# A change to a kernel

A Trainium2 kernel in raw Bass. Each change is traced through the code before it is run; then its result is given, and at the end why.

## The inputs

From the reference program:

~~~python
D_MODEL = 1024
BATCH = 1
SEQ = 256
DEPTH = 1
CHUNK = 64
Q_BLOCK = 128
SSM_WIDTH = D_MODEL // 2
SSM_GROUP = 16
SSM_GROUPS = SSM_WIDTH // SSM_GROUP
SSM_STATE = 64
ATT_HEADS = 4
ATT_SUB_DIM = 64
ATT_V_DIM = 2 * ATT_SUB_DIM
ATT_QK_WIDTH = ATT_HEADS * 2 * ATT_SUB_DIM
ATT_V_WIDTH = ATT_HEADS * ATT_V_DIM
IN_WIDTH = SSM_WIDTH + 2 * ATT_QK_WIDTH + ATT_V_WIDTH + 2 * D_MODEL
N_EXPERTS = 32
TOP_K = 4
D_EXPERT = D_MODEL
SWIGLU_ALPHA = 1.702
SWIGLU_LIMIT = 7.0
MOE_BLOCK = 256
RMS_EPS = 1e-6
kernel_name = "hybrid_s5_diffattn_moe_block"
~~~

The reference program's inputs, by name, type and shape:

~~~text
x: float32 [1, 256, 1024]
norm1_g: float32 [1, 1024]
w_in: float32 [1, 1024, 4096]
b_gate: float32 [1, 2048]
ssm_a_re: float32 [1, 32, 64]
ssm_a_im: float32 [1, 32, 64]
ssm_log_dt: float32 [1, 32]
ssm_b_re: float32 [1, 32, 64, 16]
ssm_b_im: float32 [1, 32, 64, 16]
ssm_c_re: float32 [1, 32, 16, 64]
ssm_c_im: float32 [1, 32, 16, 64]
ssm_d: float32 [1, 512]
ssm_w_glu: float32 [1, 512, 512]
ssm_b_glu: float32 [1, 512]
q_norm_g: float32 [1, 64]
k_norm_g: float32 [1, 64]
lambda_q1: float32 [1, 64]
lambda_k1: float32 [1, 64]
lambda_q2: float32 [1, 64]
lambda_k2: float32 [1, 64]
subln_g: float32 [1, 128]
w_proj_ssm: float32 [1, 512, 1024]
w_proj_att: float32 [1, 512, 1024]
w_out: float32 [1, 1024, 1024]
norm2_g: float32 [1, 1024]
w_router: float32 [1, 1024, 32]
b_router: float32 [1, 32]
w_up: float32 [1, 32, 1024, 2048]
b_up: float32 [1, 32, 2048]
w_down: float32 [1, 32, 1024, 1024]
b_down: float32 [1, 32, 1024]
~~~

## The kernel

This version passes the check below. Parts that the changes do not touch are left out, as marked.

~~~python
import math
from contextlib import ExitStack
import concourse.bass as bass
from concourse import mybir
ALU = mybir.AluOpType
ACT = mybir.ActivationFunctionType
F32 = mybir.dt.float32
I32 = mybir.dt.int32
U32 = mybir.dt.uint32
AX = mybir.AxisListType.X
P = 128
D = 1024
TOK = 256
TT = TOK // P
KT = D // P
G, PS, H = 32, 64, 16
GG = G // 2
S = G * H
L = P // H
NC = TOK // L
HEADS, SUB = 4, 64
AW = HEADS * 2 * SUB
WIN = S + 3 * AW + 2 * D
CHUNK = 64
E, TOPK = 32, 4
SLOTS = 64
EXTRA = TOK * TOPK // (SLOTS + 1)
TURN = E // 2
ALPHA, LIMIT, EPS = 1.702, 7.0, 1e-6
LAMBDA_INIT = 0.8 - 0.6 * math.exp(0.0)
BIG = 1e30
ROUND = 1.5 * 2.0 ** 23
# ... lines 33 to 35 left out
PIECE = 256
PIECES = 25
LC = 3 * E
RING = 3
SEMS = """diag scale_ps ident a_in c_in b_in vec_in d_in lam_in dve_step pool_step x_sq x_var x_rs xn xT_ps xT dt aT_in
# ... lines 41 to 47 left out
def mixer_and_experts(nc, a, out):
    ctx = ExitStack()
    with ctx:
        KB = 256
        arena = ctx.enter_context(nc.sbuf_tensor("arena", [P, 207 * KB], F32))
        u_dram = nc.dram_tensor("u_scratch", (TOK, S), F32, kind="Internal").ap()
        table_dram = nc.dram_tensor("table_scratch", (P, 3), I32, kind="Internal").ap()
        def at(kb, *dims):
            n = 1
            for d in dims:
                n *= d
            o = int(kb * KB)
            v = arena[:, o:o + n]
            names = "abcd"[:len(dims)]
            if len(dims) > 1:
                v = v.rearrange(f"p ({' '.join(names)}) -> p {' '.join(names)}",
                                **{k: d for k, d in zip(names, dims)})
            return v
        UT, DT = KT // 2, KT // 4
        SHARED = UT - 2
        ORDER = (SHARED, *range(SHARED), SHARED + 1)
        ORDER_0 = (0, 2, 1, 3)
        ORDER_LAST = (*range(SHARED, UT), *range(SHARED))
# ... lines 71 to 73 left out
        CW = 9 * H
        CR = at(0, GG, 2, CW)
        CI = at(18, GG, 2, CW)
        WR = at(36, GG, P)
        WI = at(44, GG, P)
        KK = at(36, 4, 2, P)
        WIN_M = at(52, GG, 2, P)
        MM = at(68, G, P)
        tA = at(68, GG, 9, H)
        tB = at(172, GG, 9, H)
        U = at(84, 8, 4, NC)
# ... lines 85 to 90 left out
        hx = at(96, TT, D)
# ... lines 92 to 113 left out
        mixT = at(144, KT, TOK)
# ... lines 115 to 135 left out
        small = at(205.0625, 496)
        def sm(o, *dims):
            n = 1
            for d in dims:
                n *= d
            v = small[:, o:o + n]
            names = "abc"[:len(dims)]
            if len(dims) > 1:
                v = v.rearrange(f"p ({' '.join(names)}) -> p {' '.join(names)}",
                                **{k: d for k, d in zip(names, dims)})
            return v
        g1 = sm(0, KT)
        bgate = sm(8, 16)
        bglu = sm(24, 4)
        xs = sm(28, TT)
        xs2 = sm(290 + 160, TT, 2)
        xr = sm(30, TT)
        iop = sm(32, 1)
        lamv = sm(33, 8)
        subg = sm(41, 1)
        qg = sm(42, 1)
        kg = sm(43, 1)
        dts = sm(44, 2)
        pa = sm(48, 4, GG)
        tr = sm(112, 6, GG)
        mg = sm(208, 2, GG)
        qv = sm(240, 2, TT, 8)
        smx = sm(272, 2, 2)
        nmx = sm(276, 2, 2)
        rsum = sm(280, 2, 2)
        rinv = sm(284, 2, 2)
        warm = sm(288, 1)
        hv = sm(454, TT)
        hrs = sm(456, TT)
        g2 = sm(458, KT)
        g2_rows = sm(466, KT)
        e8r, e8i = sm(290, GG), sm(306, GG)
        cfr, cfi = sm(322, GG), sm(338, GG)
        t16 = [sm(354 + 16 * i, GG) for i in range(6)]
        natA = at(158, 4, P)
        lamrow = at(198, 4, SUB)
        hT = at(152, KT, P)
        def part(tile, n):
            return tile.rearrange("p (r n j) -> p n r j", r=4, n=2)[:, n]
        bup = at(156, 512)
        bsel = at(158, SLOTS)
        bdn = at(194, 512)
        xg = at(192, KT, SLOTS)
        glu_t = at(136, 4 * P)
# ... lines 185 to 206 left out
        before = at(204.5, E)
        tabf = at(204.625, 16)
        gwT = at(148, TOK)
        h_junk = at(198, 512)
# ... lines 211 to 215 left out
        B = [ctx.enter_context(nc.psum_tensor(f"bank{i}", [P, 512], F32)) for i in range(8)]
        s = {n: ctx.enter_context(nc.semaphore(n)) for n in SEMS}
        x_in = [ctx.enter_context(nc.semaphore(f"x{t}_in")) for t in range(TT)]
        last_in = ctx.enter_context(nc.semaphore("last_piece_in"))
        slot_in = [ctx.enter_context(nc.semaphore(f"slot{i}_in")) for i in range(RING)]
        up_in = [[ctx.enter_context(nc.semaphore(f"up{i}_in")) for i in range(UT)]] * 2
        up_in[1] = up_in[0][:SHARED] + [ctx.enter_context(nc.semaphore(f"up{i}_in_odd")) for i in range(SHARED, UT)]
        dn_in = [[ctx.enter_context(nc.semaphore(f"dn{i}_in_{parity}")) for i in range(DT)]
                 for parity in ("even", "odd")]
        piece_used = ctx.enter_context(nc.semaphore("piece_used"))
        bup_in = ctx.enter_context(nc.semaphore("bup_in"))
        def slot_of(i):
            return last_piece if i == PIECES - 1 else stream[i % RING]
        def halves(i):
            return slot_of(i).rearrange("p a b -> p (a b)").rearrange("p (k n) -> p k n", k=4)
        def piece(i):
# ... lines 232 to 255 left out
        def pv(i):
            return stream[i % RING].rearrange("p a b -> p (a b)").rearrange("p (q n) -> p q n", q=4)
        w_up, w_dn, b_up = a["w_up"][0], a["w_down"][0], a["b_up"][0]
        pairs = [(gg, g2) for gg in range(GG) for g2 in range(2)]
        def probs(u, sub):
            return prob[:, u % 2, :].rearrange("p (s k) -> p s k", s=2)[:, sub, 0:P * (u % 2 + 1)]
        block = ctx.enter_context(nc.Block())
        @block.sync
        def _(sp):
            def load_up_tile(b, e, parity, j):
                sp.dma_start(up_w[parity][j],
                             w_up[bass.ds(e, 1), 2 * P * j:2 * P * (j + 1), :]
                             .rearrange("o (p r) (h n) -> p (o r) h n", r=2, h=2)).then_inc(up_in[parity][j], 16)
            def load_dn(b, e, parity, j):
                sp.dma_start(dn_w[parity][j],
                             w_dn[bass.ds(e, 1), 4 * P * j:4 * P * (j + 1), :]
                             .rearrange("o (p r) n -> p (o r) n", p=P)).then_inc(dn_in[parity][j], 16)
            for t in range(TT):
                sp.dma_start(hx[:, t, :], a["x"][0, P * t:P * t + P, :]).then_inc(x_in[t], 16)
            for dst, src in piece(0):
                sp.dma_start(dst, src).then_inc(slot_in[0], 16)
# ... lines 277 to 331 left out
                    sp.wait_ge(s["yT_ps"], 2)
                for k in ups_after.get(i, ()):
                    load_up_tile(0, 0, 0, k)
                for j in downs_after.get(i, ()):
                    load_dn(0, 0, 0, j)
            sp.wait_ge(s["mixed"], 4)
            load_up_tile(1, 1, 1, SHARED + 1)
            load_dn(1, 1, 1, 0)
            sp.wait_ge(s["out_ps"], 3)
            for q in range(4):
                sp.dma_start(bup[E * q:E * q + E], b_up[:, 512 * q:512 * q + 512]).then_inc(bup_in, 16)
            load_dn(1, 1, 1, 1)
            sp.wait_ge(s["out_ps"], 4)
            load_up_tile(1, 1, 1, SHARED)
            def load_up(b, e, parity, order=ORDER):
                for k in range(SHARED):
                    sp.wait_ge(s["up_used"], UT * b - UT + order.index(k) + 1)
                    load_up_tile(b, e, parity, k)
            def load_ahead(b, e, parity):
                sp.wait_ge(s["up_used"], UT * b - UT)
                for k in range(SHARED, UT):
                    load_up_tile(b, e, parity, k)
            def load_downs(b, e, parity):
                for j in range(DT):
                    sp.wait_ge(s["dn_used"], DT * b - 2 * DT + j + 1)
                    load_dn(b, e, parity, j)
            def expert_of(b):
                return sp.value_load(table_row[0:1, bass.ds(3 * b, 1)], min_val=0, max_val=E - 1)
            for r in range(2):
                if r == 0:
                    sp.wait_ge(s["row_used"], 1)
                else:
                    sp.wait_ge(s["up_used"], 1)
                sp.dma_start(up_w[1][0][:, r], w_up[1, 0:2 * P, :].rearrange("(p r) (h n) -> r p h n", r=2, h=2)[r])\
                    .then_inc(up_in[1][0], 16)
            for nth, j in enumerate(ORDER_0[1:]):
                sp.wait_ge(s["up_used"], nth + 2)
                if j < SHARED:
                    load_up_tile(1, 1, 1, j)
                else:
                    load_up_tile(2, 2, 0, j)
            load_downs(2, 2, 0)
# ... lines 374 to 399 left out
            for t in range(TT):
                for n in range(2):
                    sp.wait_ge(s["fin"], 2 * t + n + 1)
                    sp.dma_start(out[0, P * t:P * t + P, 512 * n:512 * n + 512],
                                 hx[:, t, 512 * n:512 * n + 512]).then_inc(s["fin_out"], 16)
            sp.wait_ge(s["fin_out"], 64)
        @block.gpsimd
        def _(pool):
            steps = [0]
            def link(ins):
                steps[0] += 1
                ins.then_inc(s["pool_step"], 1)
                pool.wait_ge(s["pool_step"], steps[0])
# ... lines 413 to 489 left out
        def _(pe):
            def piece_arrived(i):
                if i == PIECES - 1:
                    pe.wait_ge(last_in, 16)
                    return
                pe.wait_ge(slot_in[i % RING], 16 * sum(len(piece(j)) for j in range(i % RING, i + 1, RING)))
            def transposes(jobs):
                for dst, src in jobs:
                    last = pe.transpose(dst, src, ident[0:src.shape[0], 0:src.shape[0]])
                return last
# ... lines 500 to 507 left out
            def z_piece(i, tokens, bank, t):
                piece_arrived(i)
                for k in range(4):
                    last = pe.matmul(B[bank][:, :], tokens[:, 4 * (i % 2) + k, P * t:P * t + P],
                                     halves(i)[:, k, :], start=(i % 2 == 0 and k == 0),
                                     stop=(i % 2 == 1 and k == 3))
                if t == TT - 1:
                    last.then_inc(piece_used, 1)
# ... lines 516 to 536 left out
            def gate_tile(n):
                i = 8 + n // 2
                piece_arrived(i)
                if n < 2:
                    pe.wait_ge(s["u_sb"], n + 1)
                else:
                    pe.wait_ge(s["gate_sb"], n - 1)
                for k in range(KT):
                    last = pe.matmul(B[n % 2][:, 0:TOK], slot_of(i)[:, k, P * (n % 2):P * (n % 2) + P],
                                     xnT[:, k, :], start=(k == 0), stop=(k == KT - 1))
                last.then_inc(s["gate_ps"] if n % 2 == 0 else piece_used, 1)
            for n in (0, 1):
                gate_tile(n)
# ... lines 550 to 557 left out
            def turn_qk(src, after):
                for t in range(TT):
                    if after:
                        pe.wait_ge(s["qkT"], t + 1)
                    transposes([(B[2 + t][:, P * h:P * h + P], src[:, t, P * h:P * h + P])
                                for h in range(HEADS)]).then_inc(s["qkT_ps"], 1)
# ... lines 564 to 603 left out
                    def o(q):
                        return B[6 + slot // 2][32 * q:32 * q + 32, 256 * (slot % 2):256 * (slot % 2) + 256]
# ... lines 606 to 618 left out
            def turn_y():
                pe.wait_ge(s["y_sb"], 4)
                for t in range(L):
                    last = transposes([(B[6 + t // 4][:, P * (t % 4):P * (t % 4) + P],
                                        Y_sb[:, t].rearrange("p a b h -> p (a b h)"))])
                    if t % 4 == 3:
                        last.then_inc(s["yT_ps"], 1)
            units = [(h, t) for h in range(HEADS) for t in range(TT)]
            def scores(u):
                h, t = units[u]
                if u < 2:
                    pe.wait_ge(s["qkT"], 4)
                else:
                    pe.wait_ge(s["w_sb"], u - 1)
                for sub in range(2):
                    last = pe.matmul(B[2 + u % 2][:, TOK * sub:TOK * sub + P * (t + 1)],
                                     qz[:, sub, h, P * t:P * t + P], kz[:, sub, h, 0:P * (t + 1)],
                                     start=True, stop=True)
                last.then_inc(s["score"], 1)
            def turn_w(u):
                h, t = units[u]
                pe.wait_ge(s["wt"], u + 1)
                transposes([(B[2 + u % 2][:, P * j:P * j + P], wmix[:, u % 2, P * j:P * j + P])
                            for j in range(t + 1)]).then_inc(s["w_ps"], 1)
            def values(u):
                h, t = units[u]
                pe.wait_ge(s["w_sb"], u + 1)
                if u == 0:
                    pe.wait_ge(s["s_prev"], 1)
                for j in range(t + 1):
                    last = pe.matmul(B[4 + h // 2][:, TOK * (h % 2) + P * t:TOK * (h % 2) + P * t + P],
                                     v_tm[:, j, P * h:P * h + P], wTs[:, u % 2, j, :],
                                     start=(j == 0), stop=(j == t))
                last.then_inc(s["oT_ps"], 1)
            def glu():
                pe.wait_ge(s["wg"], 1)
                pe.wait_ge(s["yT"], 2)
                for q2 in range(4):
                    for q in range(4):
                        last = pe.matmul(B[q2 // 2][:, TOK * (q2 % 2):TOK * (q2 % 2) + TOK],
                                         wg[:, q, q2, :],
                                         yT[:, q, :], start=(q == 0), stop=(q == 3))
                    if q2 == 1:
                        last.then_inc(s["glu_ps"], 1)
                last.then_inc(piece_used, 1)
# ... lines 664 to 685 left out
            for n in range(KT):
# ... lines 687 to 698 left out
                if n % 4 == 3:
                    last.then_inc(piece_used, 1)
                elif n % 2 == 1:
                    last.then_inc(s["ps_ssm"], 1)
            pe.wait_ge(s["oT"], 1)
            for n in range(KT):
# ... lines 705 to 710 left out
                if n % 4 == 3:
                    last.then_inc(piece_used, 1)
                elif n % 2 == 1:
                    last.then_inc(s["ps_att"], 1)
            pe.wait_ge(s["mixed"], 4)
            def up_bias(b, banks=(0, 1)):
                pe.wait_ge(bup_in, 64)
                pe.wait_ge(s["bsel"], b + 1)
                for n in banks:
                    for h in range(2):
                        rows = slice(E * (2 * h + n), E * (2 * h + n) + E)
                        last = pe.matmul(B[n][64 * h:64 * h + 64, :], bsel[rows, :], bup[rows, :],
                                         start=True, stop=False, skip_group_check=True)
                if banks[-1] == 1:
                    last.then_inc(s["bup_used"], 1)
            def turn_h(t, half):
                pe.wait_ge(s["h"], 2 * t + half + 1)
                if t == 1:
                    pe.wait_ge(s["hT"], half + 1)
                transposes([(B[4 + half][:, P * k:P * k + P],
                             hx[:, t, P * (4 * half + k):P * (4 * half + k) + P]) for k in range(4)])\
                    .then_inc(s["hT_ps"], 1)
            def logits(t, half):
                pe.wait_ge(s["wr_g"], 1)
                pe.wait_ge(s["hT"], 2 * t + half + 1)
                for k in range(4 * half, 4 * half + 4):
                    last = pe.matmul(B[6 + t][:, 0:LC], hT[:, k, :], wr[:, k, :],
                                     start=(k == 0), stop=(k == KT - 1))
                if half == 1:
                    last.then_inc(s["lg_ps"], 1)
            def ranks(t):
                o = B[6]
                pe.wait_ge(s["routed"], t + 1)
                if t == 0:
                    pe.matmul(o[:, E:2 * E], ones, R1[:, 0:E], start=True, stop=False, skip_group_check=True)
                    pe.matmul(o[:, 0:E], ltri, R1[:, 0:E], start=False, stop=True, skip_group_check=True)\
                        .then_inc(s["rk_ps"], 1)
                else:
                    pe.matmul(o[:, E:2 * E], ltri, R1[:, E:], start=False, stop=True, skip_group_check=True)\
                        .then_inc(s["rk_ps"], 1)
            def counts():
                for u in range(TT):
                    last = pe.matmul(B[7][:, 0:E], ones, R1[:, E * u:E * u + E], start=(u == 0), stop=(u == 1),
                                     skip_group_check=True)
                last.then_inc(s["rk_ps"], 1)
            for t in range(TT):
                for i in range(21, PIECES):
                    piece_arrived(i)
                    c = i - 21
                    for k in range(4):
                        last = pe.matmul(B[2 * t + c // 2][:, :], mixT[:, 4 * (c % 2) + k, P * t:P * t + P],
                                         halves(i)[:, k, :], start=(c % 2 == 0 and k == 0),
                                         stop=(c % 2 == 1 and k == 3))
                    if c % 2 == 1:
                        last.then_inc(s["out_ps"], 1)
                    if t == 1 and c == 0:
                        turn_h(0, 0)
                        turn_h(0, 1)
                    elif t == 1 and c == 1:
                        logits(0, 0)
                        logits(0, 1)
                    elif t == 1 and c == 2:
                        turn_h(1, 0)
                        ranks(0)
            def gather_first(t):
                pe.wait_ge(s["sel"], t + 1)
                for j in range(2):
                    for n in range(2):
                        last = pe.matmul(B[2 + j][64 * n:64 * n + 64, 0:256], selg[:, t, :],
                                         hx[:, t, 512 * n + 256 * j:512 * n + 256 * j + 256],
                                         start=(t == 0), stop=(t == TT - 1), skip_group_check=True)
                    if t == TT - 1:
                        last.then_inc(s["first_rows"], 1)
            def turn_first(j):
                pe.wait_ge(s["row_right"] if j else s["row_left"], 1)
                transposes([(B[2 + j][:, P * r:P * r + P], xrow[:, P * (2 * j + r):P * (2 * j + r) + P])
                            for r in range(2)]).then_inc(s["xg_ps"], 1)
            def dense():
                pe.matmul(B[5][:, 0:256], ident, hx[:, 0, 0:256], start=True, stop=True, skip_group_check=True)
            logits(1, 0)
            turn_h(1, 1)
            gather_first(0)
            logits(1, 1)
            up_bias(0)
            dense()
            ranks(1)
            dense()
            def gather(nth):
                pe.wait_ge(s["sel"], nth + 1)
                for t in range(TT):
                    for n in range(2):
                        last = pe.matmul(B[2][64 * n:64 * n + 64, :], selg[:, t, :],
                                         hx[:, t, 512 * n:512 * n + 512], start=(t == 0), stop=(t == TT - 1),
                                         skip_group_check=True)
                last.then_inc(s["xr_ps"], 1)
            def turn_rows(nth):
                pe.wait_ge(s["xrow"], nth - 1)
                transposes([(B[2][:, P * j:P * j + P], xrow[:, P * j:P * j + P]) for j in range(4)])\
                    .then_inc(s["xg_ps"], 1)
            def scatter(last=False):
                for t in range(TT):
                    for n in range(2):
                        r = slice(64 * n, 64 * n + 64)
                        product = pe.matmul(B[4 + 2 * t + n][:, :], swT[r, t, :], y_s[r, :], start=False,
                                            stop=last, skip_group_check=True)
                        if last:
                            product.then_inc(s["summed"], 1)
            def turn_weights():
                pe.wait_ge(s["gw"], 1)
                transposes([(B[3][0:2 * E, P * t:P * t + P], gw[:, t].rearrange("p n e -> p (n e)")) for t in range(TT)]).then_inc(s["gT_ps"], 1)
            def weighted_biases():
                pe.wait_ge(s["gT"], 1)
                pe.wait_ge(s["bd_in"], 32)
                for t in range(TT):
                    for n in range(2):
                        rows = slice(E * n, E * n + E)
                        pe.matmul(B[4 + 2 * t + n][:, :], gwT[rows, P * t:P * t + P], bdn[rows, :],
                                  start=True, stop=False, skip_group_check=True)
            def expert_block(b, parity, first=False, last_block=False):
                pe.wait_ge(s["xg"], 1 if first else b + 2)
                order = ORDER_0 if first else ORDER_LAST if last_block else ORDER
                for j in order:
                    if first and j == 1:
                        pe.wait_ge(s["xg"], 2)
                    if j < SHARED:
                        pe.wait_ge(up_in[parity][j], 16 * b + (32 if j == 0 and not first else 16))
                    else:
                        pe.wait_ge(up_in[parity][j], 8 * b + (8 if parity else 16))
                    by_row = [(r, n) for r in range(2) for n in range(2)]
                    by_bank = [(r, n) for n in range(2) for r in range(2)]
# ... lines 841 to 872 left out
                for k in range(KT):
                    if k % 4 == 0:
                        pe.wait_ge(dn_in[parity][k // 4], 8 * b + (8 if parity else 16))
                    for n in range(2):
                        last = pe.matmul(B[3][64 * n:64 * n + 64, :], actT[:, k % 4, k // 4, :],
# ... lines 878 to 898 left out
        def _(act):
# ... lines 900 to 914 left out
            act.wait_ge(s["scale_ps"], 1)
            act.activation(x_scale, B[7][:, 0:TOK], ACT.Copy).then_inc(s["x_rs"], 1)
            act.wait_ge(s["trig"], 1)
            act.activation(mg[:, 0, :], pa[:, 2, :], ACT.Exp)
# ... lines 919 to 922 left out
            for t in range(TT):
                act.wait_ge(piece_used, 2)
                act.activation(u_tm[:, t, :], B[t][:, :], ACT.Copy, scale=xr[:, t:t + 1]).then_inc(s["u_sb"], 1)
            act.wait_ge(s["lam_e"], 1)
            act.activation(lamv[:, 0:2], lamv[:, 2:4], ACT.Exp).then_inc(s["lam_n"], 1)
# ... lines 928 to 933 left out
            for t in range(TT):
                act.activation(v_tm[:, t, :], B[6 + t][:, :], ACT.Copy).then_inc(s["v_sb"], 1)
            act.wait_ge(s["qk_var"], 1)
            act.activation(qv, qv, ACT.Sqrt).then_inc(s["qk_rs"], 1)
            act.wait_ge(s["vec_in"], 16 * 10)
            def gate(n):
                if n % 2 == 0:
                    act.wait_ge(s["gate_ps"], n // 2 + 1)
                else:
                    act.wait_ge(piece_used, 9 + n // 2)
                act.activation(gates[:, n, :], B[n % 2][:, 0:TOK],
                               ACT.Sigmoid, bias=bgate[:, n:n + 1]).then_inc(s["gate_sb"], 1)
            for n in range(2):
                gate(n)
            for f in range(8):
                act.wait_ge(s["wT_ps"], f + 1)
                act.activation(WIN_M[:, 2 * f:2 * f + 2].rearrange("p a b c -> p (a b c)"),
                               B[4 + f % 4][:, :], ACT.Copy).then_inc(s["wT_sb"], 1)
            act.wait_ge(s["u_back"], 64)
            act.activation(uc2.rearrange("p r s h -> p s r h"), uc.rearrange("p s (r h) -> p s r h", h=H),
                           ACT.Copy).then_inc(s["u_turn"], 1)
            for f in range(2):
                act.wait_ge(s["kk_ps"], f + 1)
                act.activation(KK[:, 2 * f:2 * f + 2].rearrange("p a b c -> p (a b c)"),
                               B[4 + f][:, :], ACT.Copy).then_inc(s["kk_sb"], 1)
            for m in range(2):
                act.wait_ge(s["U_ps"], m + 1)
                act.activation(U[:, 4 * m:4 * m + 4].rearrange("p a b c -> p (a b c)"),
                               B[6 + m][:, :], ACT.Copy).then_inc(s["U_sb"], 1)
            for m in range(2):
                act.wait_ge(s["st_ps"], m + 1)
                act.activation(S_sb[:, 2 * m:2 * m + 2].rearrange("p a b c -> p (a b c)"),
                               B[6 + m][:, :], ACT.Copy).then_inc(s["st_sb"], 1)
            for n in (2, 3, 4):
                gate(n)
            def chunk_outputs():
                for m in range(2):
                    act.wait_ge(s["y_ps"], m + 1)
                    for i in range(2):
                        act.activation(Y_sb[:, :, 2 * m + i].rearrange("p t g h -> p g t h"),
                                       B[6 + m][:, 256 * i:256 * i + 256]
                                       .rearrange("p (g t h) -> p g t h", g=2, h=H),
                                       ACT.Copy).then_inc(s["y_sb"], 1)
            def gelu_squares():
                for m in range(2):
                    act.wait_ge(s["yT_ps"], m + 1)
                    act.wait_ge(s["qkT_ps"], 4)
                    act.activation(ge1[:, 4 * m:4 * m + 4].rearrange("p a b c -> p (a b c)"),
                                   B[6 + m][:, :], ACT.Square).then_inc(s["gelu_sq"], 1)
            def softmax(u):
                t = u % 2
                act.wait_ge(s["smax"], u + 1)
                if u >= 2:
                    act.wait_ge(s["wt"], u - 1)
                for sub in range(2):
                    act.activation(probs(u, sub), B[2 + u % 2][:, TOK * sub:TOK * sub + P * (t + 1)], ACT.Exp,
                                   bias=nmx[:, u % 2, sub:sub + 1], scale=SUB ** -0.5,
                                   accum_out=rsum[:, u % 2, sub:sub + 1]).then_inc(s["prob"], 1)
            def turned(u):
                t = u % 2
                act.wait_ge(s["w_ps"], u + 1)
                if u >= 2:
                    act.wait_ge(s["oT_ps"], u - 1)
                act.activation(wTs[:, u % 2, 0:t + 1, :].rearrange("p a b -> p (a b)"),
                               B[2 + u % 2][:, 0:P * (t + 1)], ACT.Copy).then_inc(s["w_sb"], 1)
            def turned_w_glu():
                act.wait_ge(s["y_ps"], 2)
                act.wait_ge(slot_in[16 % RING], 16 * sum(len(piece(j)) for j in range(16 % RING, 17, RING)))
                for q in range(4):
                    last = act.activation(wg[:, q].rearrange("p c (t r) -> p c t r", t=4),
                                          pv(16)[:, q, :].rearrange("p (t c r) -> p c t r", t=4, c=4), ACT.Copy)
                last.then_inc(s["wg"], 1)
            def gelu_sigmoid():
                for m in range(2):
                    act.wait_ge(s["gelu_w"], m + 1)
                    act.activation(ge2[:, 4 * m:4 * m + 4].rearrange("p a b c -> p (a b c)"),
                                   ge1[:, 4 * m:4 * m + 4].rearrange("p a b c -> p (a b c)"),
                                   ACT.Sigmoid, scale=2 * math.sqrt(2 / math.pi)).then_inc(s["gelu_s"], 1)
            def squares(m):
                act.wait_ge(s["oT_ps"], 4 * m + 4)
                act.wait_ge(s["s_prev"], 1)
                act.activation(o2[:, 2 * m:2 * m + 2, :].rearrange("p a b -> p (a b)"), B[4 + m][:, :],
                               ACT.Square).then_inc(s["o_sq"], 1)
            def glu_sigmoid():
                for q in range(4):
                    if q == 0:
                        act.wait_ge(s["glu_ps"], 1)
                    if q == 2:
                        act.wait_ge(piece_used, 17)
                    act.activation(yg[:, q, :], B[q // 2][:, TOK * (q % 2):TOK * (q % 2) + TOK],
                                   ACT.Sigmoid, bias=bglu[:, q:q + 1]).then_inc(s["glu_s"], 1)
            for h in range(HEADS):
# ... lines 1026 to 1037 left out
                if h == 1:
                    chunk_outputs()
                elif h == 2:
                    gelu_squares()
            gelu_sigmoid()
# ... lines 1043 to 1045 left out
            act.activation(o_rs, o_rs, ACT.Sqrt).then_inc(s["o_rs"], 1)
            def h_square(t, half):
                act.wait_ge(s["h"], 2 * t + half + 1)
                if t + half > 0:
                    act.wait_ge(s["h_sq"], 2 * t + half)
                act.activation(h_junk, hx[:, t, 512 * half:512 * half + 512],
                               ACT.Square, accum_out=xs2[:, t, half:half + 1]).then_inc(s["h_sq"], 1)
            def h_turned(t, half):
                act.wait_ge(s["hT_ps"], 2 * t + half + 1)
                if t == 1:
                    act.wait_ge(s["lg_ps"], 1)
                act.activation(hT[:, 4 * half:4 * half + 4, :],
                               B[4 + half][:, :].rearrange("p (k n) -> p k n", k=4),
                               ACT.Copy).then_inc(s["hT"], 1)
            def h_scale(t):
                act.wait_ge(s["h_var"], t + 1)
                act.activation(hrs[:, t:t + 1], hv[:, t:t + 1], ACT.Sqrt).then_inc(s["h_rs"], 1)
            h_square(0, 0)
            h_square(0, 1)
            h_scale(0)
            h_turned(0, 0)
            h_turned(0, 1)
            h_square(1, 0)
            h_turned(1, 0)
            h_square(1, 1)
            h_turned(1, 1)
            h_scale(1)
            act.wait_ge(s["first_rows"], 1)
            act.activation(xrow.rearrange("q (j r p) -> q j r p", j=2, r=2)[:, 0],
                           B[2][:, 0:256].rearrange("q (p r) -> q r p", r=2), ACT.Copy).then_inc(s["row_left"], 1)
            act.wait_ge(s["top_e"], 1)
            for t in range(TT):
                act.activation(top_w[:, t, 0:TOPK], top_v[:, t, 0:TOPK], ACT.Exp,
                               bias=xs[:, t:t + 1], accum_out=xr[:, t:t + 1]).then_inc(s["top_x"], 1)
            def gathered_rows(nth):
                act.wait_ge(s["xr_ps"], nth - 1)
                act.activation(xrow.rearrange("q (j r p) -> q j r p", j=2, r=2),
                               B[2][:, :].rearrange("q (j p r) -> q j r p", j=2, r=2), ACT.Copy).then_inc(s["xrow"], 1)
            def expert_block(b, last_block=False):
                for n in range(2):
                    act.wait_ge(s["glu_sb"], 2 * b + n + 1)
                    act.activation(part(sig_t, n), part(glu_t, n), ACT.Sigmoid, scale=ALPHA).then_inc(s["sig"], 1)
                act.wait_ge(s["swt_ps"], b + 1)
                act.activation(swT.rearrange("p a b -> p (a b)"), B[3][:, 0:2 * P], ACT.Copy)\
                    .then_inc(s["swT"], 1)
                if not last_block:
                    gathered_rows(b + 2)
                act.wait_ge(s["aT2_ps"], b + 1)
                act.activation(actT.rearrange("p a b c -> p (a b c)"), B[3][:, :], ACT.Copy)\
                    .then_inc(s["aT2"], 1)
                act.wait_ge(s["dn_used"], DT * b + DT)
                act.activation(y_s, B[3][:, :], ACT.Copy).then_inc(s["ysb"], 1)
            act.wait_ge(s["loop_z"], 1)
            expert_block(0)
# ... lines 1100 to 1106 left out
        def _(dve):
            steps = [0]
            def link(ins):
                steps[0] += 1
                ins.then_inc(s["dve_step"], 1)
                dve.wait_ge(s["dve_step"], steps[0])
            TTo, TS, STT = dve.tensor_tensor, dve.tensor_scalar, dve.scalar_tensor_tensor
            def turned(t, half):
                dve.wait_ge(s["xT_ps"], 2 * t + half + 1)
                TTo(xT[:, 4 * half:4 * half + 4, P * t:P * t + P],
                    B[2 * t + half][:, :].rearrange("p (k n) -> p k n", k=4),
                    g1[:, 4 * half:4 * half + 4].unsqueeze(2).to_broadcast([P, 4, P]), ALU.mult)\
                    .then_inc(s["xT"], 1)
# ... lines 1120 to 1171 left out
            def per_pair(v, n):
                return v.unsqueeze(2).to_broadcast([P, GG, n])
# ... lines 1174 to 1203 left out
            def four(v, n, e):
                return v.unsqueeze(2).to_broadcast([P, GG, n, H]) if e else \
                    v.unsqueeze(3).to_broadcast([P, GG, n, H])
# ... lines 1207 to 1310 left out
            def rows_of(e):
                TS(bsel, ones[:, 0:SLOTS], e_rows[:, bass.ds(e, 1)], None, ALU.mult).then_inc(s["bsel"], 1)
            def row_max(u):
                t = u % 2
                dve.wait_ge(s["score"], u + 1)
                if u >= 2:
                    dve.wait_ge(s["prob"], 2 * (u - 1))
                link(dve.tensor_reduce(smx[:, u % 2, :], B[2 + u % 2][:, :].rearrange("p (s k) -> p s k", s=2)
                                       [:, :, 0:P * (t + 1)], AX, ALU.max))
                TS(nmx[:, u % 2, :], smx[:, u % 2, :], -SUB ** -0.5, None, ALU.mult).then_inc(s["smax"], 1)
            def difference(u):
                t = u % 2
                dve.wait_ge(s["prob"], 2 * u + 2)
                link(dve.reciprocal(rinv[:, u % 2, :], rsum[:, u % 2, :]))
                link(TTo(rinv[:, u % 2, 1:2], rinv[:, u % 2, 1:2], lamv[:, 4:5], ALU.mult))
                if u >= 2:
                    dve.wait_ge(s["w_ps"], u - 1)
                wu = wmix[:, u % 2, 0:P * (t + 1)]
                link(TS(wu, probs(u, 1), rinv[:, u % 2, 1:2], None, ALU.mult))
                STT(wu, probs(u, 0), rinv[:, u % 2, 0:1], wu, ALU.mult, ALU.add).then_inc(s["wt"], 1)
# ... lines 1331 to 1366 left out
            gf = gates.rearrange("p n t -> p (n t)")
            mf = mixT.rearrange("p n t -> p (n t)")
            for f in range(4):
                if f % 2 == 0:
                    dve.wait_ge(s["ps_ssm"], f // 2 + 1)
                else:
                    dve.wait_ge(piece_used, 18 + f // 2)
                last = TTo(mf[:, 512 * f:512 * f + 512], B[f][:, :], gf[:, 512 * f:512 * f + 512], ALU.mult)
            link(last)
            for f in range(4):
                if f % 2 == 0:
                    dve.wait_ge(s["ps_att"], f // 2 + 1)
                else:
                    dve.wait_ge(piece_used, 20 + f // 2)
                m = mtmp[:, f % 2, :]
                link(TTo(m, B[4 + f][:, :], gf[:, 2048 + 512 * f:2048 + 512 * f + 512], ALU.mult))
                TTo(mf[:, 512 * f:512 * f + 512], mf[:, 512 * f:512 * f + 512], m, ALU.add)\
                    .then_inc(s["mixed"], 1)
            dve.wait_ge(s["mixed"], 4)
            rows_of(0)
            dve.wait_ge(s["wr_in"], 64)
            TTo(wr[:, :, 0:E], wr[:, :, 0:E], g2.unsqueeze(2).to_broadcast([P, KT, E]), ALU.mult)\
                .then_inc(s["wr_g"], 1)
            def h_add(t, n):
                dve.wait_ge(s["out_ps"], 2 * t + n + 1)
                TTo(hx[:, t, 512 * n:512 * n + 512], hx[:, t, 512 * n:512 * n + 512],
                    B[2 * t + n][:, :], ALU.add).then_inc(s["h"], 1)
            def h_variance(t):
                v = hv[:, t:t + 1]
                dve.wait_ge(s["h_sq"], 2 * t + 2)
                link(TTo(v, xs2[:, t, 0:1], xs2[:, t, 1:2], ALU.add))
                link(TS(v, v, 1.0 / D, EPS, ALU.mult, ALU.add))
                dve.reciprocal(v, v).then_inc(s["h_var"], 1)
            def best_of(t):
                dve.wait_ge(s["lg_ps"], t + 1)
                dve.wait_ge(s["h_rs"], t + 1)
                link(STT(lg[:, t, :], B[6 + t][:, 0:E], hrs[:, t:t + 1], brb, ALU.mult, ALU.add))
                link(dve.max(top_v[:, t, :], lg[:, t, :]))
                link(dve.max_index(top_i[:, t, :], top_v[:, t, :], lg[:, t, :]))
                link(TTo(one_k[:, t], iota_e.unsqueeze(2).to_broadcast([P, E, TOPK]),
                         top_i[:, t, 0:TOPK].unsqueeze(1).to_broadcast([P, E, TOPK]), ALU.is_equal))
                dve.tensor_reduce(R1[:, E * t:E * t + E], one_k[:, t], AX, ALU.add).then_inc(s["routed"], 1)
            h_add(0, 0)
            h_add(0, 1)
            h_variance(0)
            h_add(1, 0)
            def ranked(t):
                dve.wait_ge(s["rk_ps"], t + 1)
                STT(rank[:, t], B[6][:, E * t:E * t + E], 1.0, R1[:, E * t:E * t + E], ALU.add, ALU.mult)\
                    .then_inc(s["rank"], 1)
                dve.wait_ge(s["rank"], t + 1)
                TS(selg[:, t, :], iota[:, 0:SLOTS], rank[:, t, 0:1], hrs[:, t:t + 1], ALU.is_equal, ALU.mult)\
                    .then_inc(s["sel"], 1)
            best_of(0)
            ranked(0)
            h_add(1, 1)
            h_variance(1)
            best_of(1)
            ranked(1)
            TS(xs, top_v[:, :, 0], -1.0, None, ALU.mult).then_inc(s["top_e"], 1)
            def one_hot(dst, e, first, weighted):
                copies = 2 if weighted else 1
                for t in range(TT):
                    last = TS(dst[:, t, :].rearrange("p (d n) -> p d n", d=copies),
                              iota[:, bass.ds(first, SLOTS)].unsqueeze(1).to_broadcast([P, copies, SLOTS]),
                              rank[:, t, bass.ds(e, 1)],
                              gw[:, t, 0, bass.ds(e, 1)] if weighted else hrs[:, t:t + 1],
                              ALU.is_equal, ALU.mult)
                return last
            def gathered(nth):
                dve.wait_ge(s["xg_ps"], nth + 1)
                TTo(xg.rearrange("p (n j) c -> p j n c", n=2),
                    B[2][:, :].rearrange("p (j n c) -> p j n c", j=4, n=2),
                    g2_rows.rearrange("p (n j) -> p j n", n=2).unsqueeze(3).to_broadcast([P, 4, 2, SLOTS]),
                    ALU.mult).then_inc(s["xg"], 1)
            def expert_block(b, this, after):
                if this is None:
                    dve.wait_ge(s["xg_ps"], 2)
                else:
                    dve.wait_ge(s["xr_ps"], b)
                if this is not None:
                    one_hot(selw, *this, True).then_inc(s["dsel"], 1)
                if after is not None:
                    one_hot(selg, *after, False).then_inc(s["sel"], 1)
                    dve.wait_ge(s["bup_used"], b + 1)
                    rows_of(after[0])
# ... lines 1453 to 1526 left out
            def entry(b):
                return [dve.value_load(table_row[0:1, bass.ds(3 * b + n, 1)], min_val=0, max_val=m)
                        for n, m in ((0, E - 1), (1, 4 * SLOTS))]
# ... lines 1530 to 1537 left out
_INS = ["x", "norm1_g", "w_in", "b_gate", "ssm_a_re", "ssm_a_im", "ssm_log_dt", "ssm_b_re", "ssm_b_im",
# ... lines 1539 to 1541 left out
def kernel(**inputs):
# ... lines 1543 to 1547 left out
    for name in _INS:
        v = np.ascontiguousarray(inputs[name])
        arrays[f"in_{name}"] = v
        aps[name] = nc.dram_tensor(f"in_{name}", v.shape, mybir.dt.from_np(v.dtype), kind="ExternalInput").ap()
    out = nc.dram_tensor("out_y", (1, TOK, D), F32, kind="ExternalOutput").ap()
# ... lines 1553 to 1556 left out
~~~

## The check

Each version is built for the chip and then run in the instruction-level simulator with its race detector on. The run must end, and the outputs must be finite and agree with the reference within bounds. A version can fail by a data race, a semaphore race, a deadlock, NaN or inf, wrong values, a read of memory that it has not written, or a refusal by the build. The simulator fills memory that was never written with NaN and refuses most reads of bytes that still belong to an earlier tile. The race detector takes semaphore waits and drains, with what follows from them, as order. Queue order serves between TensorE's matmuls and transposes, except in the row-tile case below; on another engine it does not order a compute instruction's write after an earlier compute instruction's read, whatever the distance. It also counts as data races, when nothing orders them, two engines on one PSUM bank and 32-partition quadrant, reads included; two matmuls from different row tiles of one tiling mode into one bank and quadrant; and two Pool instructions in which different Q7 cores both read or both write the same 16 partitions, the cores being counted from each operand's start partition. A wait on an engine's compute instruction covers its earlier compute instructions. Most reads of SBUF or PSUM bytes last written under another tensor's name are refused, padding included.

## Change 1, to the kernel above

~~~diff
--- before.py
+++ after.py
@@ -169,6 +169,7 @@
         hrs = sm(456, TT)
         g2 = sm(458, KT)
         g2_rows = sm(466, KT)
+        xs_right = sm(474, 1)
         e8r, e8i = sm(290, GG), sm(306, GG)
         cfr, cfi = sm(322, GG), sm(338, GG)
         t16 = [sm(354 + 16 * i, GG) for i in range(6)]
@@ -341,7 +342,7 @@
             for q in range(4):
                 sp.dma_start(bup[E * q:E * q + E], b_up[:, 512 * q:512 * q + 512]).then_inc(bup_in, 16)
             load_dn(1, 1, 1, 1)
-            sp.wait_ge(s["out_ps"], 4)
+            sp.wait_ge(s["out_ps"], 5)
             load_up_tile(1, 1, 1, SHARED)
             def load_up(b, e, parity, order=ORDER):
                 for k in range(SHARED):
@@ -730,10 +731,18 @@
                 transposes([(B[4 + half][:, P * k:P * k + P],
                              hx[:, t, P * (4 * half + k):P * (4 * half + k) + P]) for k in range(4)])\
                     .then_inc(s["hT_ps"], 1)
+            def turn_last(quarter):
+                pe.wait_ge(s["h"], 4 + quarter)
+                pe.wait_ge(s["hT"], 2)
+                transposes([(B[1 if quarter else 5][:, P * k:P * k + P],
+                             hx[:, 1, P * (4 + 2 * quarter + k):P * (4 + 2 * quarter + k) + P]) for k in range(2)])\
+                    .then_inc(s["hT_ps"], 1)
             def logits(t, half):
                 pe.wait_ge(s["wr_g"], 1)
                 pe.wait_ge(s["hT"], 2 * t + half + 1)
                 for k in range(4 * half, 4 * half + 4):
+                    if t == 1 and k == 6:
+                        pe.wait_ge(s["hT"], 5)
                     last = pe.matmul(B[6 + t][:, 0:LC], hT[:, k, :], wr[:, k, :],
                                      start=(k == 0), stop=(k == KT - 1))
                 if half == 1:
@@ -757,10 +766,22 @@
                 for i in range(21, PIECES):
                     piece_arrived(i)
                     c = i - 21
+                    if t == 1 and c == 3:
+                        for half in range(2):
+                            for k in range(4):
+                                if half == 1 and k == 2:
+                                    turn_last(0)
+                                last = pe.matmul(B[3][:, 256 * half:256 * half + 256], mixT[:, 4 + k, P:2 * P],
+                                                 halves(i)[:, k, 256 * half:256 * half + 256],
+                                                 start=False, stop=(k == 3), skip_group_check=True)
+                            last.then_inc(s["out_ps"], 1)
+                            if half == 0:
+                                logits(1, 0)
+                        continue
                     for k in range(4):
                         last = pe.matmul(B[2 * t + c // 2][:, :], mixT[:, 4 * (c % 2) + k, P * t:P * t + P],
                                          halves(i)[:, k, :], start=(c % 2 == 0 and k == 0),
-                                         stop=(c % 2 == 1 and k == 3))
+                                         stop=(c % 2 == 1 and k == 3), skip_group_check=True)
                     if c % 2 == 1:
                         last.then_inc(s["out_ps"], 1)
                     if t == 1 and c == 0:
@@ -772,9 +793,9 @@
                     elif t == 1 and c == 2:
                         turn_h(1, 0)
                         ranks(0)
-            def gather_first(t):
+            def gather_first(t, columns=range(2)):
                 pe.wait_ge(s["sel"], t + 1)
-                for j in range(2):
+                for j in columns:
                     for n in range(2):
                         last = pe.matmul(B[2 + j][64 * n:64 * n + 64, 0:256], selg[:, t, :],
                                          hx[:, t, 512 * n + 256 * j:512 * n + 256 * j + 256],
@@ -787,12 +808,11 @@
                             for r in range(2)]).then_inc(s["xg_ps"], 1)
             def dense():
                 pe.matmul(B[5][:, 0:256], ident, hx[:, 0, 0:256], start=True, stop=True, skip_group_check=True)
-            logits(1, 0)
-            turn_h(1, 1)
-            gather_first(0)
+            gather_first(0, (0,))
+            turn_last(1)
             logits(1, 1)
+            gather_first(0, (1,))
             up_bias(0)
-            dense()
             ranks(1)
             dense()
             def gather(nth):
@@ -1067,8 +1087,15 @@
             h_turned(0, 1)
             h_square(1, 0)
             h_turned(1, 0)
-            h_square(1, 1)
-            h_turned(1, 1)
+            for quarter, total in enumerate((xs2[:, 1, 1:2], xs_right)):
+                act.wait_ge(s["h"], 4 + quarter)
+                act.wait_ge(s["h_sq"], 3 + quarter)
+                act.activation(h_junk[:, 0:256], hx[:, 1, 512 + 256 * quarter:768 + 256 * quarter],
+                               ACT.Square, accum_out=total).then_inc(s["h_sq"], 1)
+                act.wait_ge(s["hT_ps"], 4 + quarter)
+                act.activation(hT[:, 4 + 2 * quarter:6 + 2 * quarter, :],
+                               B[1 if quarter else 5][:, 0:256].rearrange("p (k n) -> p k n", k=2),
+                               ACT.Copy).then_inc(s["hT"], 1)
             h_scale(1)
             act.wait_ge(s["first_rows"], 1)
             act.activation(xrow.rearrange("q (j r p) -> q j r p", j=2, r=2)[:, 0],
@@ -1391,10 +1418,18 @@
                 dve.wait_ge(s["out_ps"], 2 * t + n + 1)
                 TTo(hx[:, t, 512 * n:512 * n + 512], hx[:, t, 512 * n:512 * n + 512],
                     B[2 * t + n][:, :], ALU.add).then_inc(s["h"], 1)
+            def h_add_quarter(quarter):
+                c = 256 * quarter
+                dve.wait_ge(s["out_ps"], 4 + quarter)
+                TTo(hx[:, 1, 512 + c:768 + c], hx[:, 1, 512 + c:768 + c], B[3][:, c:c + 256], ALU.add)\
+                    .then_inc(s["h"], 1)
             def h_variance(t):
                 v = hv[:, t:t + 1]
                 dve.wait_ge(s["h_sq"], 2 * t + 2)
                 link(TTo(v, xs2[:, t, 0:1], xs2[:, t, 1:2], ALU.add))
+                if t == 1:
+                    dve.wait_ge(s["h_sq"], 5)
+                    link(TTo(v, v, xs_right, ALU.add))
                 link(TS(v, v, 1.0 / D, EPS, ALU.mult, ALU.add))
                 dve.reciprocal(v, v).then_inc(s["h_var"], 1)
             def best_of(t):
@@ -1419,7 +1454,8 @@
                     .then_inc(s["sel"], 1)
             best_of(0)
             ranked(0)
-            h_add(1, 1)
+            h_add_quarter(0)
+            h_add_quarter(1)
             h_variance(1)
             best_of(1)
             ranked(1)
~~~

### Trace

1. The hunks, in order.
- `xs_right = sm(474, 1)`: one new fp32 column of `small`.
- SP: the wait before `load_up_tile(1, 1, 1, SHARED)` goes from `out_ps` 4 to 5.
- PE: new `turn_last(quarter)`; waits on `h` 4+quarter and `hT` 2, transposes into B[5] or B[1], increments `hT_ps`.
- PE `logits`: `hT` 5 is awaited at t=1, k=6.
- PE output loop: t=1, c=3 is split into two 256-column halves of B[3], each incrementing `out_ps`. `logits(1, 0)` follows half 0, and `turn_last(0)` sits inside half 1.
- The ordinary matmul gains `skip_group_check=True`.
- `gather_first` takes `columns`.
- PE tail reordered; `turn_h(1, 1)` and one `dense()` removed.
- ACT: `h_square(1, 1)` and `h_turned(1, 1)` become two quarters.
- DVE: new `h_add_quarter`; `h_variance(1)` adds `xs_right` after `h_sq` 5; `h_add(1, 1)` replaced by two quarters.

2. `xs_right`. `g2_rows = sm(466, KT)` covers columns 466 to 473, so 474 is the next one, below 496. No printed name covers it. ACT writes it as `accum_out` at quarter 1 and takes `h_sq` to 5; DVE reads it after `dve.wait_ge(s["h_sq"], 5)`. It is a view of `arena`, so the tensor name is unchanged. The write precedes the read.

3. Counts. `out_ps`: t=0 gives 1 (c=1) and 2 (c=3), t=1 gives 3 (c=1), then 4 (half 0) and 5 (half 1); the `continue` skips the old increment. SP's wait for 5 is the last matmul of the loop, as 4 was before. `h`: `h_add` gives 1, 2, 3, the quarters 4 and 5. `hT_ps`: `turn_h` gives 1, 2, 3, `turn_last` 4 and 5. `hT` and `h_sq` on ACT likewise run 1 to 5. Each semaphore has one incrementing engine. Every printed wait has a matching increment.

4. Accumulation in B[3]. At t=1, c=2 the bank index is 2·1 + 2//2 = 3; k=0 has `start=True` and writes all 512 columns, so the bits are set everywhere. The split matmuls use `start=False` with `mixT[:, 4 + k, P:2 * P]`, equal to the old `4 * (c % 2) + k` for c=3. Between them come `logits(1, 0)` into B[7] and `turn_last(0)` into B[5]; neither clears bits in B[3]. The sums are the same as before.

5. PE order in the split block, i=24:
- half 0, k=0..3 into B[3][:, 0:256]; `out_ps` becomes 4.
- `logits(1, 0)`: waits on `wr_g` 1 and `hT` 3.
- half 1, k=0 and k=1 into B[3][:, 256:512], with no wait.
- `turn_last(0)`: waits on `h` 4 and `hT` 2.
- half 1, k=2 and k=3; `out_ps` becomes 5.

6. DVE order: `best_of(0)`, `ranked(0)`, then `h_add_quarter(0)`: `dve.wait_ge(s["out_ps"], 4 + quarter)` and `TTo(hx[:, 1, 512:768], hx[:, 1, 512:768], B[3][:, 0:256], ALU.add)`, which takes `h` to 4. This reads bank 3 on all 128 partitions.

7. Is that read ordered against the half-1 matmuls at k=0 and k=1, which write bank 3 on all four quadrants?
- Read after the matmuls: DVE's waits up to that point are `out_ps` 4, `rk_ps` 1, `lg_ps` 1, `h_rs` 1 and its own semaphores. `out_ps` 4 is attached to half 0, k=3, which covers earlier PE instructions only. `rk_ps` 1 comes from `ranks(0)` at c=2, earlier still. None follows half 1.
- Matmuls after the read: the last PE waits before them are `wr_g` 1 and `hT` 3. `hT` 3 comes from `h_turned(1, 0)`, which follows `hT_ps` 3, from `turn_h(1, 0)`, which waited on `h` 3, that is `h_add(1, 0)`. That DVE instruction precedes the quarter. The wait on `h` 4 stands in `turn_last(0)`, under `if half == 1 and k == 2`, after the two matmuls.
- The columns are disjoint (0:256 against 256:512). The Trainium skill, "PSUM — Partial Sum Buffer", states that two engines on one bank and quadrant collide even at different addresses, and the check counts this as a data race.
No order exists in either direction: a TensorE write and a VectorE read share bank 3. All lines involved are printed.

8. The rest of bank 3. Half 1, k=2 and k=3 follow `h` 4, so they are ordered after the first read. `h_add_quarter(1)` waits on `out_ps` 5, after the last write. `gather_first(0, (1,))` writes B[3][:, 0:256] after `turn_last(1)` waited on `h` 5 and after `logits(1, 1)`; that placement closes it.

9. B[2]. `gather_first(0, (0,))` writes B[2] after `sel` 1, from `ranked(0)`, which DVE issues after `h_add(1, 0)` read B[2]. Its reads of `hx[:, 0]` follow `h` 2. Closed by those waits.

10. B[5] and B[1]. `turn_last(0)` writes B[5][:, 0:256] after `hT` 2, ACT's copy out of B[5] in `h_turned(0, 1)`. `turn_last(1)` writes B[1], last read by `h_add(0, 1)` at `h` 2, covered by `h` 5. ACT reads B[1] at `hT` 5; `up_bias(0)` writes B[0] and B[1] after `logits(1, 1)` waited on `hT` 5. The remaining `dense()` writes B[5] after `hT` 4 and 5. Both banks are guarded.

11. `hT` slices. Quarter 0 writes `hT[:, 4:6]` from `hx` columns 512 to 767, quarter 1 writes `hT[:, 6:8]` from 768 to 1023. `logits(1, 1)` reads k=4, 5 after `hT` 4 and k=6, 7 after `hT` 5. The earlier readers in `logits(0, 1)` are covered by `act.wait_ge(s["lg_ps"], 1)` in `h_turned(1, 0)`. `h_junk` rewrites wait on `h_sq` 3 and 4. The variance sums three parts covering 512 + 256 + 256 columns.

12. Cycles. `h` 4 needs `out_ps` 4, and before it `rk_ps` 1, `lg_ps` 1 and `h_rs` 1, all issued ahead of `turn_last(0)`. `hT` 3 needs `hT_ps` 3 and `lg_ps` 1, both earlier on PE. ACT's quarter 0 needs `h` 4, then `hT_ps` 4, which follows it. `turn_last(1)` needs `h` 5, which needs `out_ps` 5, issued before. The removed `turn_h(1, 1)` carried `h` 4 and `hT` 2, both kept in `turn_last`; `dense()` carried no wait. No cycle appears. The lines inside `expert_block` are partly left out.

13. Weighing. Counts, values and waits hold in steps 2 to 4 and 8 to 12. Step 7 leaves one pair unordered on every schedule: DVE's read of B[3][:, 0:256] in `h_add_quarter(0)` against the k=0 and k=1 matmuls into B[3][:, 256:512]. The forecast is a data race reported as a PSUM bank conflict on bank 3.

Verdict before the run: it fails with a data race (chance of passing: 4 in 100).

### Result

The version failed with a data race.

~~~text
PsumBankConflict: PSUM bank conflict (core 0): DVE READ(bank3) and the earlier PE WRITE(bank3) both use PSUM bank 3, partitions 0-31, and nothing orders them: the earlier instruction is PE instruction #603 and engine DVE is only synchronized with PE instructions through #597.
Prior Instruction I-1501 :  PE Matmult out=[dt.float32@bank3_set+256:[[512, 128], [1, 256]]] in=[dt.float32@arena_set+29440:[[52992, 128], [1, 256]], dt.float32@arena_set+38272:[[52992, 128], [1, 128]]] start_tensor_calc=False stop_tensor_calc=False tile_size=(128, 128) tile_position=(0, 0) 
Current Instruction I-2765 : DVE TensorTensor wait:S[out_ps]>=4 out=[dt.float32@arena_set+26112:[[52992, 128], [1, 256]]] in=[dt.float32@arena_set+26112:[[52992, 128], [1, 256]], dt.float32@bank3_set:[[512, 128], [1, 256]]] op=AluOpType.add  update:S[h]++1
~~~

## Trying a fix

Step 7 found it: PE #603 is the half-1, k=1 matmul at bank3+256, while `out_ps` 4 covers PE only through #597, half 0's last. Half 1 must wait for `h` 4 before its first bank 3 write; `turn_last(0)` already carries that wait.

~~~diff
--- before.py
+++ after.py
@@ -770,5 +770,5 @@
                         for half in range(2):
                             for k in range(4):
-                                if half == 1 and k == 2:
+                                if half == 1 and k == 0:
                                     turn_last(0)
                                 last = pe.matmul(B[3][:, 256 * half:256 * half + 256], mixT[:, 4 + k, P:2 * P],
~~~

All four half-1 matmuls now follow `h` 4, so the quarter-0 read of bank 3 is finished, and `out_ps` 5 still guards quarter 1. No count changes. `h` 4 needs only `out_ps` 4, `rk_ps` 1, `lg_ps` 1 and `h_rs` 1, whose PE work is issued earlier, so no cycle appears. The split, the early transposes and `logits(1, 0)` stay. What remains is a hidden fault in left-out lines, such as a user of column 474. Chance of passing: 87 in 100.

The patched version passed the check.

The run confirms that no conflict on bank 3 is left once `turn_last(0)` stands before half 1's first matmul; the patched version was not run on a chip. The patch cures the fault and keeps the split, but gives up the overlap of the k=0 and k=1 matmuls with the quarter-0 add. Another mend would accumulate the right half in a free bank from c=2 on, such as B[0], whose last reader `h_add(0, 0)` is covered by `h` 1; `h_add_quarter(1)` would then read that bank.

## Why change 1 failed

The rule is in the Trainium skill, "PSUM — Partial Sum Buffer": two engines on one bank and quadrant collide even at disjoint columns. In the earlier kernel `h_add(1, 1)` read bank 3 only after `out_ps` 4, then attached to the last output matmul into that bank. On a chip the fault can show whenever the accesses overlap in time: that page reports a collision error and wrong data for the reader (not run on a chip).

The trace in hindsight. Step 7 decided it: it tested both directions and applied the bank and quadrant rule to disjoint columns. Step 2 checked column 474 against printed names only, and step 12 left the `expert_block` lines open; the patched version changes neither `xs_right` nor the semaphore counts, and it passed in the simulator.

To carry over. When a matmul output is split by columns so that a consumer can start on the first part early, check that every later matmul into the same PSUM bank and quadrant is ordered against that consumer, before or after it, directly or through another engine; disjoint columns do not separate two engines.
